# A change to a kernel

A Trainium2 kernel in raw Bass. Each change is traced through the code before it is run; then its result is given, and at the end why.

## The inputs

From the reference program:

~~~python
D_MODEL = 1024
BATCH = 1
SEQ = 256
DEPTH = 1
N_MEM = 256
N_HEADS_A = 8
HEAD_DIM_A = 64
WIDTH_A = N_HEADS_A * HEAD_DIM_A
DILATED_PATTERNS = ((128, 1), (512, 4), (2048, 16))
N_HEADS_B = 8
QK_NOPE_DIM = 64
QK_ROPE_DIM = 32
V_DIM_B = 64
WIDTH_B = N_HEADS_B * V_DIM_B
Q_LORA_RANK = 256
KV_LORA_RANK = 128
ROPE_THETA = 10000.0
MIX_WIDTH = WIDTH_A + WIDTH_B
IN_PROJ_WIDTH = 3 * WIDTH_A + Q_LORA_RANK + KV_LORA_RANK + QK_ROPE_DIM
NUM_BUCKETS = 32
MAX_DISTANCE = 1024
N_HEADS_MEM = 4
HEAD_DIM_MEM = D_MODEL // N_HEADS_MEM
N_EXPERTS = 32
TOP_K = 4
D_EXPERT = D_MODEL
SWIGLU_LIMIT = 7.0
SWIGLU_ALPHA = 1.702
EXPERT_BLOCK = 256
Q_BLOCK = 128
EPS = 1e-6
NEG_INF = -1e30
kernel_name = "hybrid_dilated_mla_moe_encoder"
_drawn_inputs = setup_inputs
def setup_inputs(seed: int = 0) -> dict:
    key = jax.random.key(seed)
    ks = jax.random.split(key, 32)
    f32 = jnp.float32
    L = DEPTH
    def nrm(k, shape, scale):
        return jax.random.normal(k, shape, f32) * scale
    def gain(k, shape):
        return 1.0 + 0.05 * jax.random.normal(k, shape, f32)
    x = nrm(ks[0], (BATCH, SEQ, D_MODEL), 1.0)
    mem = nrm(ks[1], (BATCH, N_MEM, D_MODEL), 1.0)
    positions = (jnp.arange(SEQ, dtype=jnp.int32)[None, :]
                 + jax.random.randint(ks[2], (BATCH, 1), 0, 1024, dtype=jnp.int32))
    return {
        "x": x,
        "mem": mem,
        "positions": positions,
        "g_mix": gain(ks[3], (L, D_MODEL)),
        "w_in": nrm(ks[4], (L, D_MODEL, IN_PROJ_WIDTH), D_MODEL ** -0.5),
        "g_q_a": gain(ks[5], (L, Q_LORA_RANK)),
        "w_q_b": nrm(ks[6], (L, Q_LORA_RANK, N_HEADS_B * (QK_NOPE_DIM + QK_ROPE_DIM)), Q_LORA_RANK ** -0.5),
        "g_kv_a": gain(ks[7], (L, KV_LORA_RANK)),
        "w_kv_b": nrm(ks[8], (L, KV_LORA_RANK, N_HEADS_B * (QK_NOPE_DIM + V_DIM_B)), KV_LORA_RANK ** -0.5),
        "rel_bias": nrm(ks[9], (NUM_BUCKETS, N_HEADS_A), 0.5),
        "g_out_a": gain(ks[10], (L, WIDTH_A)),
        "g_out_b": gain(ks[11], (L, WIDTH_B)),
        "w_o": nrm(ks[12], (L, MIX_WIDTH, D_MODEL), MIX_WIDTH ** -0.5),
        "g_xattn": gain(ks[13], (L, D_MODEL)),
        "g_mem": gain(ks[14], (L, D_MODEL)),
        "w_mq": nrm(ks[15], (L, D_MODEL, D_MODEL), D_MODEL ** -0.5),
        "w_mkv": nrm(ks[16], (L, D_MODEL, 2 * D_MODEL), D_MODEL ** -0.5),
        "w_mo": nrm(ks[17], (L, D_MODEL, D_MODEL), D_MODEL ** -0.5),
        "g_moe": gain(ks[18], (L, D_MODEL)),
        "w_router": nrm(ks[19], (L, D_MODEL, N_EXPERTS), D_MODEL ** -0.5),
        "b_router": nrm(ks[20], (L, N_EXPERTS), 0.01),
        "w_gate_up": nrm(ks[21], (L, N_EXPERTS, D_MODEL, 2 * D_EXPERT), D_MODEL ** -0.5),
        "b_gate_up": nrm(ks[22], (L, N_EXPERTS, 2 * D_EXPERT), 0.02),
        "w_down": nrm(ks[23], (L, N_EXPERTS, D_EXPERT, D_MODEL), D_EXPERT ** -0.5),
        "b_down": nrm(ks[24], (L, N_EXPERTS, D_MODEL), 0.02),
        "g_final": gain(ks[25], (D_MODEL,)),
    }
def setup_inputs(seed=0):
    import zlib
    import numpy as np
    out = dict(_drawn_inputs(seed))
    spreads = {}
    factors = {'g_xattn': 3.959, 'g_mem': 2.746, 'b_gate_up': 6.829, 'b_down': 7.861, 'b_router': 3.597}
    for name, (base, spread) in spreads.items():
        noise = np.random.default_rng([zlib.crc32(name.encode()), seed]).standard_normal(out[name].shape)
        drawn = base * np.exp(spread * noise) if base else spread * noise
        out[name] = __import__('jax').numpy.asarray(drawn.astype(out[name].dtype))
    for name, factor in factors.items():
        out[name] = (out[name] * factor).astype(out[name].dtype)
    return out
~~~

## The kernel

This version passes the check below. Parts that the changes do not touch are left out, as marked.

~~~python
import concourse.bass as bass
from concourse import mybir
from contextlib import ExitStack
import numpy as np
P = 128
D = 1024
SEQ = 256
TT = SEQ // P
KC = D // P
HEADS, DH = 8, 64
WA = HEADS * DH
QL, KVL = 256, 128
ROPE, NOPE = 32, 64
DQB = NOPE + ROPE
ZW = 3 * WA + QL + KVL + ROPE
ZN = ZW // 4
MH, MDH = 4, 256
NB = 32
# ... lines 19 to 32 left out
NORMS = ("x", "mem", "z", "o", "h", "h2", "f")
MEANS = {"x": 1, "mem": 2, "z": 3, "o": 4, "h": 5, "h2": 6, "f": 8}
# ... lines 35 to 40 left out
ORDER = list(range(15, 0, -1)) + [0] + list(range(17, 32))
STEPS = [-1e9] + [1 - FROM[b + 1] for b in range(14, 0, -1)] + [0] + [FROM[b - 16] for b in range(17, 32)]
C_ID = 0
# ... lines 44 to 51 left out
G_MIX, G_X, G_MEM, G_MOE, G_OUT, G_QA, G_KVA = 0, 8, 16, 24, 32, 40, 42
G_END = 43
FRONT = 64
EXTRA = 512
def shape_constants():
    c, logm = np.zeros((P, C_END), np.float32), np.zeros((P, TT * SEQ), np.float32)
    p = np.arange(P)
    c[:, C_ID:C_ID + P] = np.eye(P)
    for t in range(TT):
        off = np.arange(SEQ)[None, :] - (t * P + p)[:, None]
        n = sum(((off % d == 0) & (np.abs(off) <= w // 2)).astype(int) for w, d in PATTERNS)
        logm[:, t * SEQ:(t + 1) * SEQ] = np.where(n > 0, np.log(np.maximum(n, 1)), -1e30)
    c[:, C_UP:C_UP + P] = p[:, None] < p[None, :]
    c[:, C_IOTA:C_IOTA + SEQ] = np.arange(SEQ)[None, :]
    c[:, C_EXP:C_EXP + NE] = np.arange(NE)[None, :]
    c[:, C_STEP] = (STEPS + [1e9])[0:NB] * (P // NB)
    c[:, C_FREQ:C_FREQ + ROPE // 2] = np.float32(10000.0) ** (-np.arange(0, ROPE, 2, dtype=np.float32) / ROPE)
# ... lines 69 to 75 stand in the diff
    i32, u32 = mybir.dt.int32, mybir.dt.uint32
    ALU = mybir.AluOpType
    ACT = mybir.ActivationFunctionType
    X = mybir.AxisListType.X
    ctx = ExitStack()
    with ctx:
# ... lines 82 to 87 left out
        gain = work[:, FRONT - G_END:FRONT]
# ... lines 89 to 103 left out
        def prob_area(lo, n):
            return region(7, lo, n)
        def spl(ap, t):
            return ap.rearrange("p (t d) -> p t d", t=t)
# ... lines 108 to 123 left out
        def over(ap, shape):
            return ap.to_broadcast(shape)
        ident = cst[:, C_ID:C_ID + P]
# ... lines 127 to 132 left out
        v_b = spl(region(0, 3072, TT * WA), TT)
        wmo = spl(ring[:, 8 * SLOT:8 * SLOT + KC * D], KC)
        def wmkv(k):
            return region((2, 3, 4, 5)[k // 2], k % 2 * 2 * D, 2 * D)
        wo = spl(ring[:, 2 * SLOT:2 * SLOT + KC * D], KC)
        wmq = spl(ring[:, 4 * SLOT:4 * SLOT + KC * D], KC)
# ... lines 139 to 144 stand in the diff
        rope_t = region(6, 3328, 4 * HEADS * ROPE // 2)
        square_s = spl(region(6, 2560, 2 * SEQ), 2)
        square_sum = spl(region(6, 3072, 2 * SEQ), 2)
# ... lines 148 to 150 left out
        nT = spl(nT_flat, KC)
        oT = oT_m = nT
# ... lines 153 to 177 left out
        score = [prob_area(i * 1024, 1024).rearrange("p (g t k) -> p g t k", g=2, t=TT) for i in range(NSET)]
        probT = region(6, 0, 2048).rearrange("p (j g m q) -> p j g m q", j=2, g=2, m=TT)
        warm = prob_area(2816, 256).bitcast(bf16)
        square_early = prob_area(0, TT * D)
        prob_m = spl(prob_area(0, NL * SEQ), NL)
        probT_m = prob_area(1024, 2 * TT * SEQ).rearrange("p (j m q) -> p j m q", j=2, m=TT)
# ... lines 184 to 186 left out
        log_m = prob_area(3072, TT * SEQ)
        posrow, posrow_i = prob_area(3584, SEQ), prob_area(3840, SEQ).bitcast(i32)
        quad = ctx.enter_context(nc.psum_tensor("quad", [P, 2048], f32))
        bank = [quad[:, 512 * i:512 * (i + 1)] for i in range(4)]
        y_banks = ctx.enter_context(nc.psum_tensor("y_banks", [P, 2048], f32))
        bank += [y_banks[:, 512 * i:512 * (i + 1)] for i in range(4)]
        score_banks = quad[:, :].rearrange("p (j g t k) -> p j g t k", j=2, g=2, t=TT)
        names = """
# ... lines 195 to 201 stand in the diff
            oT_ready osq_ready oss_pool ocol_mm ocol_read wo_mm h_ready h_sq
            hT_mm hTs_ready qm_mm qm_ready sm_mm mmax_ready em_ready pm_ready pmT_mm pmT_ready
            om_mm om_ready wm_mm h2_ready h2_sq h3T_mm h3T_ready rt_mm
# ... lines 205 to 209 left out
        S = {n: ctx.enter_context(nc.semaphore(n)) for n in names}
# ... lines 211 to 236 left out
        stats_of = {n: (st(16 * i, 4), st(16 * i + 4, 4), st(16 * i + 8, 4), st(16 * i + 12, 4))
# ... lines 238 to 247 left out
        nm8, dn8, mark = work[:, 0:8], work[:, 8:16], work[:, 16:20]
# ... lines 249 to 256 left out
        def _(sp):
            half_row = ZW // 2
            sp.dma_start(work[:, FRONT - G_END:FRONT + SEQ], xT[:, 0:G_END + SEQ]).then_inc(S["ld_first"], 16)
            sp.dma_start(win(0, half_row, ZW - half_row), w_in[0:P, half_row:ZW]).then_inc(S["ld_half"], 16)
            sp.dma_start(nT_flat[:, SEQ:KC // 2 * SEQ], xT[:, G_END + SEQ:G_END + KC // 2 * SEQ]).then_inc(S["ld_xT_lo"], 16)
            sp.dma_start(win(1), w_in[P:2 * P, :]).then_inc(ld_eighth[1], 16)
            sp.dma_start(nT_flat[:, KC // 2 * SEQ:KC * SEQ], xT[:, G_END + KC // 2 * SEQ:]).then_inc(S["ld_xT_hi"], 16)
            for k in range(2, KC):
                sp.dma_start(win(k), w_in[k * P:(k + 1) * P, :]).then_inc(ld_eighth[k], 16)
                if k == 2:
                    for t in range(TT):
                        sp.dma_start(h[:, t, :], x[t * P:(t + 1) * P, :]).then_inc(S["ld_x"], 16)
                if k == 3:
                    sp.dma_start(cst[:, :], consts).then_inc(S["ld_cst"], 16)
# ... lines 271 to 276 stand in the diff
                    sp.dma_start(wqb, w_q_b.rearrange("(c p) n -> p c n", p=P)).then_inc(S["ld_lora"], 16)
                    sp.dma_start(wkvb, w_kv_b).then_inc(S["ld_lora"], 16)
            wgu = w_gate_up.rearrange("e c p n -> c p e n")
            wdn = w_down.rearrange("e c p n -> c p e n")
            def load_chunk(j):
                e, c = divmod(j, NCH)
                src = wgu[c // 2, :, e, :] if c < NGU else wdn[0, :, e, :]
                sp.dma_start(slot(j), src[:, c % 2 * SLOT:(c % 2 + 1) * SLOT]).then_inc(ld_slot[j % NSLOT], 16)
            def load_quarter(j, q, landed):
                e, c = divmod(j, NCH)
# ... lines 287 to 292 left out
            sp.dma_start(wo, w_o.rearrange("(c p) n -> p c n", p=P)).then_inc(S["ld_wo"], 16)
# ... lines 294 to 323 left out
            def refill_in_quarters(j, lasts):
                e, c = divmod(j - NSLOT, NCH)
# ... lines 326 to 336 left out
            for e in range(LEAD, NE):
# ... lines 338 to 341 left out
                for j in range(e * NCH, (e + 1) * NCH):
# ... lines 343 to 346 left out
                    elif j in QUARTERED:
                        refill_in_quarters(j, lasts)
                    elif j in ld_tail:
# ... lines 350 to 352 left out
                    elif not pair_second(j):
# ... lines 354 to 365 left out
        def _(act):
            act.dma_start(win(0, 0, ZW // 2), w_in[0:P, 0:ZW // 2]).then_inc(ld_eighth[0], 16)
            act.wait_ge(S["ld_first"], 16)
            act.dma_start(poscol_i[:, :], pos_col).then_inc(S["ld_small"], 16)
            act.dma_start(posrow_i[:, :], pos.rearrange("(a n) -> a n", a=1).to_broadcast([P, SEQ])).then_inc(S["ld_small"], 16)
            act.dma_start(posk_i[:, :], posk).then_inc(S["ld_small"], 16)
            act.dma_start(relc[:, :], rel_cur).then_inc(S["ld_small"], 16)
            act.dma_start(relp[:, :], rel_prev).then_inc(S["ld_small"], 16)
            act.dma_start(brow, b_router.rearrange("(a n) -> a n", a=1).to_broadcast([P, NE])).then_inc(S["ld_small"], 16)
            def root(of, n):
                ms, y0 = stats_of[of][1][:, 0:n], stats_of[of][2][:, 0:n]
                act.wait_ge(S["ms_ready"], MEANS[of])
                act.activation(y0, ms, ACT.Sqrt).then_inc(S["root_ready"], 1)
            def fetch_table(i, func):
                act.activation(stat[:, 212 + i:213 + i], stats_of["x"][3][:, 0:1], func)
            for t in range(TT):
                act.wait_ge(S["ld_x"], 32)
                act.activation(spare[:, t * D:(t + 1) * D], h[:, t, :], ACT.Square,
                               accum_out=stats_of["x"][0][:, t:t + 1]).then_inc(S["x_sq"], 1)
            root("x", 2)
            act.wait_ge(S["ld_mem"], 16)
            for t in range(TT):
                act.activation(spare[:, t * D:(t + 1) * D], v_mem[:, t, :], ACT.Square,
                               accum_out=stats_of["mem"][0][:, t:t + 1]).then_inc(S["mem_sq"], 1)
# ... lines 390 to 400 stand in the diff
                act.activation(spare[:, t * 512:t * 512 + QL], z[:, t, 3 * WA:3 * WA + QL], ACT.Square,
                               accum_out=stats_of["z"][0][:, t:t + 1]).then_inc(S["z_sq"], 1)
                act.activation(spare[:, t * 512 + QL:t * 512 + QL + KVL], z[:, t, 3 * WA + QL:3 * WA + QL + KVL],
                               ACT.Square, accum_out=stats_of["z"][0][:, 2 + t:3 + t]).then_inc(S["z_sq"], 1)
            root("z", 4)
            def mem_keys(j, b):
                act.wait_ge(S["kT_mm"], j + 1)
                act.activation(kT_mem[:, 2 * j:2 * j + 2, :], spl(bank[b][:, :], 2), ACT.Copy).then_inc(S["kT_ready"], 1)
# ... lines 409 to 417 stand in the diff
                t, n = divmod(j, 2)
                act.activation(qb[:, t, n * 384:(n + 1) * 384], bank[j][:, 0:384], ACT.Copy,
                               scale=stats_of["z"][3][:, t:t + 1]).then_inc(S["qb_ready"], 1)
            for j in range(2):
                act.wait_ge(S["aT_mm"], j + 1)
                act.activation(qT_a[:, 2 * j:2 * j + 2, :], spl(bank[j][:, :], 2), ACT.Copy,
# ... lines 424 to 429 stand in the diff
                act.wait_ge(S["q96_mm"], j + 1)
                act.activation(qT96[0:DQB, 2 * j:2 * j + 2, :], spl(bank[j][0:DQB, :], 2), ACT.Copy,
                               scale=DQB ** -0.5).then_inc(S["q96_ready"], 1)
            for j in range(4):
                act.wait_ge(S["k96_mm"], j + 1)
                act.activation(kT96[0:DQB, 2 * j:2 * j + 2, :], spl(bank[4 + j][0:DQB, :], 2), ACT.Copy).then_inc(S["k96_ready"], 1)
            def exponentials(c):
# ... lines 437 to 439 left out
                for g in range(2):
                    for t in range(TT):
                        u = 4 * c + 2 * g + t
                        src = score[c % NSET][:, g, t, :] if c < 4 else score_banks[:, c % 2, g, t, :]
                        ins = act.activation(score[c % NSET][:, g, t, :], src, ACT.Exp, bias=nmax[:, u:u + 1],
                                             scale=-1.0 if c < 4 else 1.0, accum_out=den[:, u:u + 1])
                ins.then_inc(S["e_ready"], 1)
            def transposed(c):
# ... lines 448 to 450 left out
                act.activation(probT[:, c % 2, 0, :, :], spl(bank[4][:, :], 2), ACT.Copy).then_inc(S["pT_act"], 1)
            def pair_out(c):
                act.wait_ge(S["pv_mm"], c + 1)
                o = bank[PV_BANKS[c]][:, 0:SEQ]
                act.activation(oT[:, c, :], o, ACT.Copy, scale=gain[:, G_OUT + c:G_OUT + c + 1]).then_inc(S["oT_ready"], 1)
# ... lines 456 to 470 left out
            for t in range(TT):
                act.wait_ge(S["h_ready"], 3 * t + 5)
                act.activation(square_early[:, t * D:(t + 1) * D], h[:, t, :], ACT.Square,
                               accum_out=stats_of["h"][0][:, t:t + 1]).then_inc(S["h_sq"], 1)
            root("h", 2)
            fetch_table(1, ACT.Exp)
            for j in range(4):
                act.wait_ge(S["qm_mm"], j + 1)
                act.activation(qT_m[:, 2 * j:2 * j + 2, :], spl(bank[4 + j][:, :], 2), ACT.Copy,
                               scale=MDH ** -0.5).then_inc(S["qm_ready"], 1)
            def mem_transposed(v):
# ... lines 482 to 484 left out
                act.activation(probT_m[:, v % 2, :, :], spl(bank[2 + v % 2][:, :], 2), ACT.Copy).then_inc(S["pmT_ready"], 1)
            def mem_out(v):
                act.wait_ge(S["om_mm"], v + 1)
                act.activation(oT_m[:, 2 * v:2 * v + 2, :], spl(bank[4 + v % 2][:, :], 2), ACT.Copy).then_inc(S["om_ready"], 1)
            act.wait_ge(S["rs_ready"], SCALES["h"])
            for u in range(MH * TT):
# ... lines 491 to 493 left out
                act.activation(prob_m[:, u % NL, :], bank[(0, 1, 6, 7)[u % 4]][:, 0:SEQ], ACT.Exp, bias=nm8[:, u:u + 1],
                               scale=stats_of["h"][3][:, u % TT:u % TT + 1],
# ... lines 496 to 504 left out
            def half_squared(t, n):
                act.wait_ge(S["h2_ready"], 2 * t + n + 1)
                act.activation(square_late[n], h[:, t, n * 512:(n + 1) * 512], ACT.Square, scale=D ** -0.5,
                               accum_out=stats_of["h2"][0][:, 2 * t + n:2 * t + n + 1]).then_inc(S["h2_sq"], 1)
            def token_root(t):
                act.wait_ge(S["ms_ready"], MEANS["h2"] + t)
                act.activation(stats_of["h2"][2][:, t:t + 1], stats_of["h2"][1][:, t:t + 1], ACT.Sqrt).then_inc(S["root_ready"], 1)
# ... lines 512 to 515 left out
            def gathered_copy(w):
                act.wait_ge(S["gathered"], w + 1)
                act.activation(xg_s, bank[2][:, :], ACT.Copy).then_inc(S["xg_copied"], 1)
# ... lines 519 to 524 left out
            for i in range(2):
                act.activation(xg_s[:, 256 * i:256 * (i + 1)], bank[2][:, 256 * i:256 * (i + 1)], ACT.Copy).then_inc(S["xg_copied"], 1)
            act.wait_ge(S["gtT_mm"], 1)
            act.activation(gT, bank[3][0:NE, 0:SEQ], ACT.Copy).then_inc(S["gtT_ready"], 1)
            act.wait_ge(S["counts_ready"], 1)
            items = act.value_load(items_i[0:1, :], min_val=NE, max_val=NITEM - 1)
            with act.Fori(0, items) as w:
                act.wait_ge(S["gate_ready"], w + 1)
                act.activation(sig_s, gate_s, ACT.Sigmoid, scale=ALPHA).then_inc(S["sig_ready"], 1)
                gathered_copy(w + 1)
                act.wait_ge(S["hid_mm"], w + 1)
                for i in range(2):
                    act.activation(hT[:, 256 * i:256 * (i + 1)], bank[2][:, 256 * i:256 * (i + 1)], ACT.Copy).then_inc(S["hid_ready"], 1)
                act.wait_ge(S["chunks_used"], w * NCH + NCH)
                act.wait_ge(S["scattered"], w + 1)
                act.activation(o_s, bank[3][:, :], ACT.Copy).then_inc(S["out_copied"], 1)
                act.wait_ge(S["gsel_mm"], w + 1)
                act.activation(gsel, bank[2][:, 0:TT * P], ACT.Copy).then_inc(S["gsel_ready"], 1)
            fetch_table(4, ACT.Sqrt)
            ss, ms, y0, rs = stats_of["f"]
            act.wait_ge(S["y_done"], 1)
            act.activation(spare[:, 0:512], bank[4][:, :], ACT.Square, scale=D ** -0.5,
                           accum_out=ss[:, 0:1]).then_inc(S["f_sq"], 1)
            act.wait_ge(S["y_done"], 2)
            act.activation(col_area(0, D), y_banks[:, D:2 * D], ACT.Square, scale=D ** -0.5,
                           accum_out=ss[:, 2:3]).then_inc(S["f_sq"], 1)
            root("f", 2)
            act.wait_ge(S["rs_ready"], SCALES["f"])
# ... lines 553 to 558 stand in the diff
                    if c % 4 > 1:
                        pool.wait_ge(S["oss_pool"], sums_through(c - 1))
                    pool.tensor_tensor(square_sum[:, c // 4, :], square_sum[:, c // 4, :], square_s[:, c % 2, :],
# ... lines 562 to 569 left out
        def _(dve):
# ... lines 571 to 575 left out
            def mean_square(of, n, width):
                ss, ms = stats_of[of][0][:, 0:n], stats_of[of][1][:, 0:n]
                dve.tensor_scalar(ms, ss, 1.0 / width, EPS, ALU.mult, ALU.add).then_inc(S["ms_ready"], 1)
            def refine(of, n):
                ms, y0, rs = (a[:, 0:n] for a in stats_of[of][1:4])
# ... lines 581 to 586 left out
                link(dve.tensor_tensor(rs, nw, y0, ALU.mult))
                return rs
            def with_gain(dst, src, col, n, m):
                return dve.tensor_tensor(dst, src, over(gain[:, col:col + n].unsqueeze(2), [P, n, m]), ALU.mult)
            dve.memset(warm, 0.0).then_inc(S["warm_ready"], 1)
            dve.wait_ge(S["ld_first"], 16)
            for k in range(KC):
# ... lines 594 to 597 left out
                dve.tensor_scalar(nT[:, k, :], nT[:, k, :], gain[:, G_MIX + k:G_MIX + k + 1], None, ALU.mult).then_inc(S["xT_ready"], 1)
            dve.wait_ge(S["x_sq"], 2)
# ... lines 600 to 605 left out
            def bucket_steps(half_no):
                n = SEQ // 8
                keys = posk_f[:, half_no * n:(half_no + 1) * n]
                dve.scalar_tensor_tensor(steps[half_no], over(keys.unsqueeze(2), [P, n, SEQ]), cst[:, C_STEP:C_STEP + 1],
                                         over(posrow[:, :].unsqueeze(1), [P, n, SEQ]), ALU.subtract,
                                         ALU.is_ge).then_inc(S["steps_ready"], 1)
            rs = refine("x", 2)
            dve.tensor_copy(mark[:, 3:4], rs[:, 0:1]).then_inc(S["rs_ready"], 1)
# ... lines 614 to 619 left out
            link(dve.tensor_scalar(cnt_t, ang, float(1 / (2 * np.pi)), magic, ALU.mult, ALU.add))
            link(dve.tensor_scalar(cnt_t, cnt_t, -magic, None, ALU.add))
            c1 = 6.28125
            c2 = float(np.float32(np.round((2 * np.pi - c1) * 2 ** 21) / 2 ** 21))
            c3 = float(2 * np.pi - c1 - c2)
# ... lines 625 to 629 left out
            dve.tensor_scalar(red, red, -1.0, float(np.pi / 2), ALU.mult, ALU.add).then_inc(S["trig_in"], 1)
# ... lines 631 to 640 left out
            link(dve.tensor_copy(up_bf[:, :], cst[:, C_UP:C_UP + P]))
            dve.memset(ones_bf, 1.0).then_inc(S["ones_ready"], 1)
            bucket_steps(0)
# ... lines 644 to 663 stand in the diff
            dve.tensor_scalar(ms[:, 2:4], ss[:, 2:4], 1.0 / KVL, EPS, ALU.mult, ALU.add).then_inc(S["ms_ready"], 1)
            rs = refine("z", 4)
            dve.tensor_copy(mark[:, 0:1], rs[:, 0:1]).then_inc(S["rs_ready"], 1)
            bucket_steps(1)
            for j in range(4):
                t, n = divmod(j, 2)
# ... lines 670 to 673 left out
                r = rs[:, 2 + t:3 + t]
# ... lines 675 to 679 left out
            def rotary():
                dve.wait_ge(S["sin_ready"], 1)
                sin_c, cos_c = trig[:, 0:32], trig[:, 32:64]
                for t in range(TT):
                    dve.wait_ge(S["qb_ready"], 4)
                    qh = qb[:, t, :].rearrange("p (h n) -> p h n", h=HEADS)
                    kz = z[:, t, ZW - ROPE:ZW].unsqueeze(1)
                    kd = k96[:, t, :].rearrange("p (h n) -> p h n", h=HEADS)
                    for src, nh, base in ((qh, HEADS, NOPE), (kz, 1, 0)):
                        a, b = src[:, :, base:base + half], src[:, :, base + half:base + ROPE]
                        cb = over(cos_c[:, t * half:(t + 1) * half].unsqueeze(1), [P, nh, half])
                        sbc = over(sin_c[:, t * half:(t + 1) * half].unsqueeze(1), [P, nh, half])
# ... lines 692 to 699 left out
                        else:
                            full = [P, HEADS, half]
                            dve.tensor_tensor(kd[:, :, NOPE:NOPE + half], over(tm[0], full), over(tm[1], full), ALU.subtract)
                            dve.tensor_tensor(kd[:, :, NOPE + half:DQB], over(tm[2], full), over(tm[3], full),
# ... lines 704 to 712 left out
            def add_counts(hf, t):
# ... lines 714 to 716 left out
                dve.tensor_tensor(part_of, part_of, over(log_m[:, lo:lo + P].unsqueeze(1), [P, HEADS, P]),
# ... lines 718 to 727 left out
                add_counts(1, t)
            dve.wait_ge(S["counts_in"], 4)
            def score_minima(c):
# ... lines 731 to 736 stand in the diff
                        ins = dve.tensor_tensor_reduce(score[c % NSET][:, g, t, :], score_banks[:, c % 2, g, t, :],
                                                       bias[:, t, 2 * c + g, :], 1.0, 3.0e38, ALU.add, ALU.min,
                                                       nmax[:, u:u + 1])
# ... lines 740 to 744 left out
            def normalise(c):
# ... lines 746 to 749 left out
                dve.tensor_tensor(e4, e4, over(r4.unsqueeze(2), [P, 4, SEQ]), ALU.mult).then_inc(S["p_ready"], 1)
# ... lines 751 to 755 left out
            for i in range(NPAIR + 2):
                if i < 4:
                    score_minima(i)
                elif i < NPAIR:
# ... lines 760 to 765 left out
            dve.tensor_scalar(stats_of["o"][1], bank[7][:, 0:4], 1.0 / WA, EPS, ALU.mult, ALU.add).then_inc(S["ms_ready"], 1)
            dve.wait_ge(S["ms_ready"], MEANS["o"])
            dve.tensor_copy(mark[:, 1:2], stats_of["o"][1][:, 0:1]).then_inc(S["ocol_read"], 1)
            rs = refine("o", 4)
            def mixed_gained(t, b):
                dve.wait_ge(S["hT_mm"], 2 * t + b + 1)
                with_gain(hT_s[:, 4 * b:4 * b + 4, t * P:(t + 1) * P], spl(bank[2 * t + b][:, :], 4),
                          G_X + 4 * b, 4, P).then_inc(S["hTs_ready"], 1)
            for i, j in enumerate(WO_ORDER):
# ... lines 775 to 784 left out
                dve.scalar_tensor_tensor(hs, bank[WO_BANKS[j]][:, :], rs[:, 2 * t + g:2 * t + g + 1], hs,
# ... lines 786 to 789 left out
            rs = refine("h", 2)
            dve.tensor_copy(mark[:, 2:3], rs[:, 0:1]).then_inc(S["rs_ready"], 1)
# ... lines 792 to 820 left out
            def token_rs(t):
                ss, ms, y0, rs = stats_of["h2"]
# ... lines 823 to 830 left out
                dve.tensor_tensor(rs[:, t:t + 1], nw, y0[:, t:t + 1], ALU.mult).then_inc(S["rs_ready"], 1)
# ... lines 832 to 843 left out
            def choose(e, off):
                for t in range(TT):
                    dve.tensor_scalar(pick[:, t, :], cst[:, bass.ds(off + C_IOTA, BLK)], place_e[:, t, bass.ds(e, 1)],
                                      stats_of["h2"][3][:, t:t + 1], ALU.is_equal, ALU.mult).then_inc(S["pick_ready"], 1)
            def choose_bias(e):
                dve.tensor_copy(bsel[0:96, :], over(cst[0:96, bass.ds(e + C_MOD, 1)], [96, BLK])).then_inc(S["bsel_ready"], 1)
            def columns_out(src, c, n):
                halves = gain[:, G_MOE:G_MOE + KC].rearrange("p (n c) -> p c n", n=2)[:, c:c + n, :]
                cols = [a[:, c * P:(c + n) * P].rearrange("p (c n s) -> p c n s", c=n, n=2) for a in (xgT, src)]
                dve.tensor_tensor(cols[0], cols[1], over(halves.unsqueeze(3), [P, n, 2, BLK]), ALU.mult).then_inc(S["xg_ready"], 1)
# ... lines 854 to 950 left out
            ss, ms, y0, rs = stats_of["f"]
            def out_scaled(t, n):
                dve.scalar_tensor_tensor(h[:, t, n * 512:(n + 1) * 512], bank[4 + 2 * t + n][:, :], rs[:, t:t + 1],
# ... lines 954 to 962 left out
            rs = refine("f", 2)
            dve.tensor_copy(mark[:, 0:1], rs[:, 0:1]).then_inc(S["rs_ready"], 1)
# ... lines 965 to 969 left out
        def _(pe):
            mm = pe.matmul
            pe.wait_ge(S["warm_ready"], 1)
            for i in range(9):
                mm(bank[7][:, :], warm[:, 0:P], warm[:, :], start=True, stop=True)
            for k in range(KC):
                pe.wait_ge(S["xT_ready"], k + 1)
                pe.wait_ge(ld_eighth[k], 16)
                for t, n in ([(t, n) for n in range(4) for t in range(TT)] if k == 0 else
                             [(t, n) for t in range(TT) for n in range(4)]):
                    if k == 0 and (t, n) == (0, 2):
                        pe.wait_ge(S["ld_half"], 16)
                    ins = mm(bank[4 * t + n][:, 0:ZN], nT[:, k, t * P:(t + 1) * P], win(k, n * ZN, ZN),
# ... lines 983 to 1009 stand in the diff
                if c % 2:
                    ins.then_inc(S["kT_mm"], 1)
            def mem_values_in(t, banks):
                for n in range(2):
                    for k in range(KC):
# ... lines 1015 to 1023 stand in the diff
                    for k in range(2):
                        ins = mm(bank[2 * t + n][:, 0:384], znT[:, k, t * P:(t + 1) * P], wqb[:, k, n * 384:(n + 1) * 384],
                                 start=(k == 0), stop=(k == 1))
                    ins.then_inc(S["qb_mm"], 1)
            pe.wait_ge(S["kT_ready"], 2)
            for t in range(TT):
                for n in range(2):
                    mm(bank[4 + 2 * t + n][:, :], znT[:, 2, t * P:(t + 1) * P], wkvb[:, n * 512:(n + 1) * 512],
                       start=True, stop=True).then_inc(S["kvb_mm"], 1)
            for c in range(8):
                if c % 2 == 0:
                    pe.wait_ge(S["qb_ready"], c // 2 + 1)
                for t in range(TT):
                    ins = pe.transpose(bank[c // 2][:, c % 2 * SEQ + t * P:c % 2 * SEQ + (t + 1) * P],
                                       z[:, t, c * P:(c + 1) * P], ident)
                if c % 2:
                    ins.then_inc(S["aT_mm"], 1)
            def bias_fill(f):
# ... lines 1042 to 1044 left out
                for k in range(4):
                    ins = mm(bank[f % 4][:, 96 * k:96 * (k + 1)], steps[hf][:, 4 * c + k, t * P:(t + 1) * P], delta4[:, :],
# ... lines 1047 to 1049 left out
            mem_keys(4, 4)
# ... lines 1051 to 1055 left out
            for c in range(5, 8):
                for k in range(KC):
                    ins = mm(bank[2 + c // 2][:, c % 2 * SEQ:(c % 2 + 1) * SEQ], wmkv(k)[:, c * P:(c + 1) * P], nT[:, k, :],
# ... lines 1059 to 1065 left out
            for n in range(2):
                for k in range(KC):
                    ins = mm(bank[6 + n][:, :], nT[:, k, 0:P], wmkv(k)[:, D + n * 512:D + (n + 1) * 512],
# ... lines 1069 to 1076 left out
            for src, first, done in ((qb, 0, S["q96_mm"]), (k96, 4, S["k96_mm"])):
                if first:
                    pe.wait_ge(S["kT_ready"], 4)
                    pe.wait_ge(S["v_ready"], 2)
# ... lines 1081 to 1127 left out
            def late_values(n, ks):
                if ks[0] == 0:
                    pe.wait_ge(S["v_ready"], n + 2)
# ... lines 1131 to 1176 left out
            for j in WO_ORDER[2:]:
                if j == 2:
                    pe.wait_ge(S["oT_ready"], 8)
                if j == 3:
                    pe.wait_ge(S["oss_pool"], sums_through(NPAIR - 1))
                    pe.wait_ge(S["osq_ready"], NPAIR)
                    for tt in range(TT):
                        for a in range(2):
                            ins = mm(bank[7][:, 2 * tt + a:2 * tt + a + 1], square_sum[:, a, tt * P:(tt + 1) * P], one[:, :],
# ... lines 1186 to 1206 left out
            for c in range(3, KC):
                mem_queries(c, range(KC))
            def mem_scores(u):
# ... lines 1210 to 1215 stand in the diff
                    pe.wait_ge(S["em_ready"], u - 3)
                for j in range(2):
                    c = 2 * hd + j
                    ins = mm(bank[(0, 1, 6, 7)[u % 4]][:, 0:SEQ], qT_m[:, c, t * P:(t + 1) * P], kT_mem[:, c, :],
                             start=(j == 0), stop=(j == 1))
                ins.then_inc(S["sm_mm"], 1)
            def mem_probs(hd):
# ... lines 1223 to 1225 left out
                for t in range(TT):
                    for m in range(TT):
                        ins = pe.transpose(bank[2 + hd % 2][:, m * SEQ + t * P:m * SEQ + (t + 1) * P],
                                           prob_m[:, (2 * hd + t) % NL, m * P:(m + 1) * P], ident)
                ins.then_inc(S["pmT_mm"], 1)
            def mem_values(hd):
# ... lines 1232 to 1234 left out
                for j in range(2):
                    for m in range(TT):
                        c = 2 * hd + j
                        ins = mm(bank[4 + hd % 2][:, j * SEQ:(j + 1) * SEQ], v_mem[:, m, c * P:(c + 1) * P],
# ... lines 1239 to 1252 left out
            def memory_out(j, ks):
                t, n = divmod(j, 2)
                for k in ks:
                    if j == 0 and k == KC - 2:
                        pe.wait_ge(S["om_ready"], MH)
                    ins = mm(bank[(0, 1, 6, 7)[j]][:, :], oT_m[:, k, t * P:(t + 1) * P],
                             wmo[:, k, n * 512:(n + 1) * 512], start=(k == 0), stop=(k == KC - 1))
                return ins
            def columns(t, b):
                pe.wait_ge(S["h2_ready"], 2 * t + b + 1)
                for c in range(4 * b, 4 * b + 4):
                    ins = pe.transpose(bank[2 + 2 * t + b][:, c % 4 * P:(c % 4 + 1) * P], h[:, t, c * P:(c + 1) * P], ident)
                ins.then_inc(S["h3T_mm"], 1)
            def router(t, b):
                pe.wait_ge(S["h3T_ready"], 2 * t + b + 1)
                for k in range(4 * b, 4 * b + 4):
                    ins = mm(bank[t][:, 0:NE], h3T[t][:, k, :], wr[:, k, :], start=(k == 0), stop=(k == KC - 1))
# ... lines 1270 to 1297 left out
            mm(bank[3][:, 64:96], ones_bf[:, :], mask_bf[:, 1, :], start=False, stop=True).then_inc(S["rank_mm"], 1)
# ... lines 1299 to 1331 left out
            def item(w, j):
# ... lines 1333 to 1375 left out
                for t in range(TT):
                    ins = pe.transpose(bank[2][:, t * P:(t + 1) * P], gtok[:, t, :, :].rearrange("p n s -> p (n s)"), ident)
# ... lines 1378 to 1385 left out
            for i in range(2):
                pe.wait_ge(S["xg_copied"], i + 1)
                for c in range(2 * i, 2 * i + 2):
                    ins = pe.transpose(bank[3 - i][:, c * P:(c + 1) * P], xg_s[:, c * P:(c + 1) * P], ident)
# ... lines 1390 to 1392 left out
            for t in range(TT):
                ins = pe.transpose(bank[3][0:NE, t * P:(t + 1) * P], gates_e[:, t, :], ident)
# ... lines 1395 to 1397 left out
            def down_biases():
                pe.wait_ge(S["gtT_ready"], 1)
                pe.wait_ge(S["ld_late"], 64)
                for t in range(TT):
                    for n in range(2):
                        ins = mm(bank[4 + 2 * t + n][:, :], gT[:, t * P:(t + 1) * P], bdn[:, n * 512:(n + 1) * 512],
# ... lines 1404 to 1415 left out
def kernel(x, mem, positions, g_mix, w_in, g_q_a, w_q_b, g_kv_a, w_kv_b, rel_bias, g_out_a, g_out_b, w_o,
# ... lines 1417 to 1420 left out
    def cols(g):
        return np.asarray(g).reshape(-1, P).T
    def by_partition(w, chunks):
        w = np.asarray(w)
        return w.reshape(NE, chunks, -1, P, w.shape[-1]).transpose(0, 1, 3, 2, 4).reshape(NE, chunks, P, -1)
    def by_column(a):
        return a.T.reshape(KC, P, SEQ).transpose(1, 0, 2).reshape(P, KC * SEQ)
    pos = np.ascontiguousarray(np.asarray(positions)[0])
    rel = np.asarray(rel_bias)
    rel_cur = np.concatenate([rel[ORDER], rel[:1]])
    rel_prev = np.concatenate([np.zeros((1, HEADS), rel.dtype), rel[ORDER]])
    consts, log_counts = shape_constants()
# ... lines 1433 to 1439 stand in the diff
        "rel_cur": np.tile(rel_cur, (P // NB, 1)), "rel_prev": np.tile(rel_prev, (P // NB, 1)),
        "w_o": w_o[0], "w_mq": w_mq[0], "w_mkv": w_mkv[0], "w_mo": w_mo[0],
# ... lines 1442 to 1446 left out
    for name, a in ins.items():
        a = np.ascontiguousarray(a)
# ... lines 1449 to 1451 left out
    encoder_kernel(nc, *args)
    r = run_bass_kernel_spmd(nc, [arrays], core_ids=[0])
    return r.results[0]["out"].reshape(1, SEQ, D)
~~~

## The check

Each version is built for the chip and then run in the instruction-level simulator with its race detector on. The run must end, and the outputs must be finite and agree with the reference within bounds. A version can fail by a data race, a semaphore race, a deadlock, NaN or inf, wrong values, a read of memory that it has not written, or a refusal by the build. The simulator fills memory that was never written with NaN and refuses most reads of bytes that still belong to an earlier tile.

## Change 1, to the kernel above

~~~diff
--- before.py
+++ after.py
@@ -69,7 +69,7 @@
     c[:, C_MOD:C_MOD + NE] = (p % NE)[:, None] == np.arange(NE)[None, :]
     c[:, C_ITEM:C_ITEM + NITEM] = np.arange(NITEM)[None, :]
     return c, logm
-def encoder_kernel(nc, x, xT, mem, pos, pos_col, posk, consts, log_counts, w_in, w_q_b, w_kv_b, rel_cur, rel_prev, w_o,
+def encoder_kernel(nc, x, xT, mem, memT, pos, pos_col, posk, consts, log_counts, w_in, w_q_b, w_kv_b, rel_cur, rel_prev, w_o,
                    w_mq, w_mkv, w_mo, w_router, b_router, w_gate_up, b_gate_up, w_down, b_down,
                    g_final, out):
     f32, bf16 = mybir.dt.float32, mybir.dt.bfloat16
@@ -139,6 +139,7 @@
         kT_flat = region(10, 0, KC * SEQ)
         kT_mem = spl(kT_flat, KC)
         v_mem = spl(region(10, 2048, TT * D), TT)
+        memT_flat, mem_row = kT_flat, prob_area(2304, SEQ)
         wqb = spl(region(6, 0, 2 * HEADS * DQB), 2)
         wkvb = region(6, 1536, HEADS * (NOPE + DH))
         znT = spl(region(6, 2560, 3 * SEQ), 3)
@@ -195,7 +196,7 @@
             ends_ready ms_ready root_ready rs_ready
             warm_ready ld_x ld_first ld_xT_lo ld_xT_hi ld_half ld_mem ld_cst ld_small ld_lora ld_wo ld_wmq ld_wmo ld_wr ld_late st_out
             vec_chain
-            x_sq xT_ready z_mm z_act z_vec mem_sq memn_ready mT_mm mT_ready
+            x_sq xT_ready xT_used ld_memT mem_row mem_row_out kT_scaled z_mm z_act z_vec mem_sq mem_rs mT_ready
             trig_in sin_ready ones_ready zT_mm zT_ready z_sq qb_mm qb_ready kvb_mm
             kvb_ready kT_mm kT_ready v_mm v_ready aT_mm qTa_ready kTa_ready steps_ready bias_mm bias_ev counts_in
             ropek_ready q96_mm q96_ready k96_mm k96_ready s_mm s_read e_ready p_ready pT_mm pT_act pT_vec pv_mm
@@ -271,6 +272,8 @@
                     sp.dma_start(log_m, log_counts).then_inc(S["ld_cst"], 16)
                 if k == 4:
                     sp.dma_start(v_mem, mem.rearrange("(t p) d -> p t d", p=P)).then_inc(S["ld_mem"], 16)
+                if k == 5:
+                    sp.dma_start(memT_flat, memT).then_inc(S["ld_memT"], 16)
             for k in range(KC):
                 sp.dma_start(wmkv(k), w_mkv[k * P:(k + 1) * P, :]).then_inc(ld_mkv[k], 16)
                 if k == 1:
@@ -390,11 +393,24 @@
             root("mem", 2)
             act.wait_ge(S["trig_in"], 1)
             act.activation(trig[:, 0:64], trig[:, 64:128], ACT.Sin).then_inc(S["sin_ready"], 1)
+            def mem_columns(k):
+                if k < KC - 1:
+                    act.wait_ge(S["xT_used"], k + 1)
+                else:
+                    act.wait_ge(S["z_mm"], 8)
+                act.activation(nT[:, k, :], memT_flat[:, k * SEQ:(k + 1) * SEQ], ACT.Copy,
+                               scale=gain[:, G_MEM + k:G_MEM + k + 1]).then_inc(S["mT_ready"], 1)
+            act.wait_ge(S["ld_memT"], 16)
+            for k in range(KC - 2):
+                mem_columns(k)
             act.wait_ge(S["rs_ready"], SCALES["x"])
             for i in range(0, 8, 2):
                 act.wait_ge(S["z_mm"], i + 1)
                 act.activation(z[:, i // 4, (i % 4) * ZN:(i % 4 + 1) * ZN], bank[i][:, 0:ZN], ACT.Copy,
                                scale=stats_of["x"][3][:, i // 4:i // 4 + 1]).then_inc(S["z_act"], 1)
+                if i == 0:
+                    mem_columns(KC - 2)
+            mem_columns(KC - 1)
             act.wait_ge(S["z_act"], 4)
             act.wait_ge(S["z_vec"], 4)
             for t in range(TT):
@@ -409,9 +425,10 @@
             def mem_values_out(j, b):
                 act.wait_ge(S["v_mm"], j + 1)
                 t, n = divmod(j, 2)
-                act.activation(v_mem[:, t, n * 512:(n + 1) * 512], bank[b][:, :], ACT.Copy).then_inc(S["v_ready"], 1)
-            mem_keys(0, 6)
-            mem_keys(1, 7)
+                act.activation(v_mem[:, t, n * 512:(n + 1) * 512], bank[b][:, :], ACT.Copy,
+                               scale=stats_of["mem"][3][:, t:t + 1]).then_inc(S["v_ready"], 1)
+            mem_keys(0, 4)
+            mem_keys(1, 5)
             act.wait_ge(S["rs_ready"], SCALES["z"])
             for j in range(4):
                 act.wait_ge(S["qb_mm"], j + 1)
@@ -424,6 +441,7 @@
                                scale=-DH ** -0.5).then_inc(S["qTa_ready"], 1)
             mem_keys(2, 4)
             mem_keys(3, 5)
+            act.wait_ge(S["mem_rs"], 1)
             mem_values_out(0, 6)
             mem_values_out(1, 7)
             for j in range(4):
@@ -553,6 +571,11 @@
             act.activation(h[:, 0, 512:D], bank[5][:, :], ACT.Copy, scale=rs[:, 0:1]).then_inc(S["f_scaled"], 1)
         @block.gpsimd
         def _(pool):
+            pool.wait_ge(S["mem_row_out"], 1)
+            for j in range(4):
+                pool.wait_ge(S["kT_ready"], j + 1)
+                pool.tensor_tensor(kT_mem[:, 2 * j:2 * j + 2, :], kT_mem[:, 2 * j:2 * j + 2, :],
+                                   over(mem_row.unsqueeze(1), [P, 2, SEQ]), ALU.mult).then_inc(S["kT_scaled"], 1)
             for c in range(NPAIR):
                 if c % 4:
                     pool.wait_ge(S["osq_ready"], c + 1)
@@ -644,20 +667,16 @@
             dve.wait_ge(S["mem_sq"], 2)
             mean_square("mem", 2, D)
             rs = refine("mem", 2)
-            for t in range(TT):
-                dve.tensor_scalar(v_mem[:, t, :], v_mem[:, t, :], rs[:, t:t + 1], None, ALU.mult).then_inc(S["memn_ready"], 1)
+            dve.tensor_copy(mark[:, 1:2], rs[:, 0:1]).then_inc(S["mem_rs"], 1)
             for i in range(1, 8, 2):
                 dve.wait_ge(S["z_mm"], i + 1)
                 dve.tensor_scalar(z[:, i // 4, (i % 4) * ZN:(i % 4 + 1) * ZN], bank[i][:, 0:ZN],
                                   stats_of["x"][3][:, i // 4:i // 4 + 1], None, ALU.mult).then_inc(S["z_vec"], 1)
-            for i in range(2 * TT):
-                b, t = divmod(i, TT)
-                dve.wait_ge(S["mT_mm"], i + 1)
-                with_gain(nT[:, 4 * b:4 * b + 4, t * P:(t + 1) * P], spl(bank[2 * t + b][:, :], 4),
-                          G_MEM + 4 * b, 4, P).then_inc(S["mT_ready"], 1)
             dve.wait_ge(S["zT_mm"], 1)
-            with_gain(znT[:, 0:2, :], spl(bank[4][:, :], 2), G_QA, 2, SEQ).then_inc(S["zT_ready"], 1)
-            with_gain(znT[:, 2:3, :], spl(bank[5][:, 0:SEQ], 1), G_KVA, 1, SEQ).then_inc(S["zT_ready"], 1)
+            with_gain(znT[:, 0:2, :], spl(bank[6][:, :], 2), G_QA, 2, SEQ).then_inc(S["zT_ready"], 1)
+            with_gain(znT[:, 2:3, :], spl(bank[7][:, 0:SEQ], 1), G_KVA, 1, SEQ).then_inc(S["zT_ready"], 1)
+            dve.wait_ge(S["mem_row"], 1)
+            dve.tensor_copy(mem_row, bank[7][:, SEQ:2 * SEQ]).then_inc(S["mem_row_out"], 1)
             dve.wait_ge(S["z_sq"], 4)
             ss, ms = stats_of["z"][0:2]
             dve.tensor_scalar(ms[:, 0:2], ss[:, 0:2], 1.0 / QL, EPS, ALU.mult, ALU.add)
@@ -731,6 +750,8 @@
                 dve.wait_ge(S["s_mm"], c + 1)
                 if c >= NSET:
                     dve.wait_ge(S["pT_mm"], c - 2)
+                if c == 2:
+                    dve.wait_ge(S["kT_scaled"], 4)
                 for g in range(2):
                     for t in range(TT):
                         u = 4 * c + 2 * g + t
@@ -983,27 +1004,27 @@
                              start=(k == 0), stop=(k == KC - 1))
                     if k == KC - 1:
                         ins.then_inc(S["z_mm"], 1)
+                    elif (t, n) == (TT - 1, 3):
+                        ins.then_inc(S["xT_used"], 1)
             pe.wait_ge(S["ld_cst"], 32)
-            pe.wait_ge(S["z_act"], 2)
-            pe.wait_ge(S["z_vec"], 2)
-            pe.wait_ge(S["memn_ready"], TT)
-            for b in range(2):
+            def latent_columns():
+                pe.wait_ge(S["z_act"], 4)
+                pe.wait_ge(S["z_vec"], 4)
+                for c in range(3):
+                    for t in range(TT):
+                        ins = pe.transpose(bank[6 + c // 2][:, c % 2 * SEQ + t * P:c % 2 * SEQ + (t + 1) * P],
+                                           z[:, t, 3 * WA + c * P:3 * WA + (c + 1) * P], ident)
+                ins.then_inc(S["zT_mm"], 1)
+            def memory_row():
+                pe.wait_ge(S["mem_rs"], 1)
                 for t in range(TT):
-                    for c in range(4 * b, 4 * b + 4):
-                        ins = pe.transpose(bank[2 * t + b][:, c % 4 * P:(c % 4 + 1) * P], v_mem[:, t, c * P:(c + 1) * P], ident)
-                    ins.then_inc(S["mT_mm"], 1)
-            pe.wait_ge(S["z_act"], 4)
-            pe.wait_ge(S["z_vec"], 4)
-            for c in range(3):
-                for t in range(TT):
-                    ins = pe.transpose(bank[4 + c // 2][:, c % 2 * SEQ + t * P:c % 2 * SEQ + (t + 1) * P],
-                                       z[:, t, 3 * WA + c * P:3 * WA + (c + 1) * P], ident)
-            ins.then_inc(S["zT_mm"], 1)
+                    ins = mm(bank[7][:, SEQ + t * P:SEQ + (t + 1) * P], over(stats_of["mem"][3][:, t:t + 1], [P, P]), ident,
+                             start=True, stop=True)
+                ins.then_inc(S["mem_row"], 1)
             def mem_keys(c, b):
                 for k in range(KC):
                     if c == 0:
-                        if k % 4 == 0:
-                            pe.wait_ge(S["mT_ready"], k // 2 + 2)
+                        pe.wait_ge(S["mT_ready"], k + 1)
                         pe.wait_ge(ld_mkv[k], 16)
                     ins = mm(bank[b][:, c % 2 * SEQ:(c % 2 + 1) * SEQ], wmkv(k)[:, c * P:(c + 1) * P], nT[:, k, :],
                              start=(k == 0), stop=(k == KC - 1))
@@ -1015,9 +1036,15 @@
                         ins = mm(bank[banks[n]][:, :], nT[:, k, t * P:(t + 1) * P], wmkv(k)[:, D + n * 512:D + (n + 1) * 512],
                                  start=(k == 0), stop=(k == KC - 1))
                     ins.then_inc(S["v_mm"], 1)
+            pe.wait_ge(S["z_act"], 3)
+            pe.wait_ge(S["z_vec"], 3)
             for c in range(4):
-                mem_keys(c, 6 + c // 2)
+                mem_keys(c, 4 + c // 2)
+                if c == 0:
+                    latent_columns()
+                    memory_row()
             pe.wait_ge(S["zT_ready"], 2)
+            pe.wait_ge(S["mem_row_out"], 1)
             pe.wait_ge(S["ld_lora"], 32)
             for t in range(TT):
                 for n in range(2):
@@ -1210,6 +1237,8 @@
                 hd, t = divmod(u, TT)
                 if u < MH:
                     pe.wait_ge(S["qm_ready"], u + 1 if u >= 2 else hd + 1)
+                if u == 0:
+                    pe.wait_ge(S["kT_scaled"], 4)
                 if u in (2, 3):
                     pe.wait_ge(S["qm_ready"], 4)
                 if u >= 4:
@@ -1433,7 +1462,7 @@
     gains = np.concatenate([cols(g_mix), cols(g_xattn), cols(g_mem), cols(g_moe), cols(g_out_a),
                             cols(g_out_b), cols(g_q_a), cols(g_kv_a)], axis=1)
     ins = {
-        "x": np.asarray(x)[0], "xT": np.concatenate([gains, by_column(np.asarray(x)[0])], axis=1), "mem": np.asarray(mem)[0], "pos": pos, "pos_col": pos.reshape(TT, P).T,
+        "x": np.asarray(x)[0], "xT": np.concatenate([gains, by_column(np.asarray(x)[0])], axis=1), "mem": np.asarray(mem)[0], "memT": by_column(np.asarray(mem)[0]), "pos": pos, "pos_col": pos.reshape(TT, P).T,
         "posk": np.repeat(pos.reshape(SEQ // 4, 4).T, NB, axis=0),
         "consts": consts, "log_counts": log_counts,
         "w_in": w_in[0], "w_q_b": w_q_b[0], "w_kv_b": w_kv_b[0],
~~~

### Trace

1. The diff, hunk by hunk.
- Signature: new DRAM input `memT`.
- `memT_flat` aliases `kT_flat` (region 10, 0..2048); `mem_row` is `prob_area(2304, SEQ)`, elements 2304..2560.
- Semaphores: adds `xT_used ld_memT mem_row mem_row_out kT_scaled mem_rs`; drops `memn_ready mT_mm`.
- SP: DMA of `memT` into `memT_flat` at k == 5.
- ACT: `mem_columns(k)` copies `memT_flat` into `nT[:, k, :]` with gain; values scaled by `stats_of["mem"][3]`; `mem_keys(0, 4)`, `(1, 5)`; wait on `mem_rs`.
- Pool: scales `kT_mem` by `mem_row`.
- DVE: drops the `v_mem` scaling and the transposed copies; `znT` from banks 6, 7; copies bank 7 columns 256..512 to `mem_row`; waits `kT_scaled` at c == 2.
- PE: `xT_used`; `latent_columns` into banks 6, 7; `memory_row` into bank 7; keys c = 0..3 into banks 4, 5; new waits.
- Host: `memT = by_column(mem)`.

2. ACT overwrites `nT[:, k, :]`: has PE finished reading it? The last matmul of trip k is (t, n) = (1, 3) in both loop orders, and it carries `xT_used` for k = 0..6, values 1..7. The Trainium skill, "TensorE: Matmul & The Clock Gate", states that matmuls start and end in program order. `mem_columns(0)` waits 1, `(5)` waits 6, `(6)` waits 7, `(7)` waits `z_mm` 8. PE's z loop waits on nothing from ACT, so no cycle forms. `mT_ready` counts 1..8 in k order, matching PE's `k + 1`. DVE's earlier write of `nT` precedes PE's read through `xT_ready`.

3. `memT_flat` shares bytes with `kT_mem`. ACT's `mem_keys(0, 4)` writes `kT_mem[:, 0:2]` after `kT_mm` 1, posted at c = 1, after PE waited `mT_ready` 8 during c = 0. All eight reads of `memT_flat` are complete. The DMA has `ld_memT` to itself and ACT waits 16. The definition of `region`, and any other early user of region 10, is left out.

4. Banks 4 and 5 for the keys. In the z loop bank i holds z block i. `z_act` 3 covers banks 0, 2, 4; `z_vec` 3 covers 1, 3, 5. Both waits precede `mem_keys(0, 4)`. `latent_columns` waits 4 and 4 before banks 6 and 7. The transposes into bank 6 between c = 0 and c = 1 touch no open group: c = 0 ended with `stop`, and c = 1 clears only bits and writes columns 256..512. The kvb matmuls into banks 4..7 follow `kT_ready` 2, `zT_ready` 2 and `mem_row_out` 1, so reuse there is ordered.

5. Bank 7, the new pair of writers. `latent_columns` at c = 2 writes `bank[7][:, 0:256]` (t = 0: 0..128, t = 1: 128..256) and the last transpose posts `zT_mm` 1. PE then runs `memory_row`: `pe.wait_ge(S["mem_rs"], 1)`, two matmuls into `bank[7][:, 256:384]` and `[:, 384:512]`, all 128 partitions, then `mem_row` 1.
DVE: `dve.wait_ge(S["zT_mm"], 1)`, `with_gain` from `bank[6]`, then `with_gain(znT[:, 2:3, :], spl(bank[7][:, 0:SEQ], 1), ...)`, and only afterwards `dve.wait_ge(S["mem_row"], 1)`.
Is DVE's read of bank 7 columns 0..256 ordered against PE's writes to columns 256..512? From PE's side: `mem_rs` is posted by DVE before its z loop, long before the read, so it orders nothing here; `zT_ready` 2 is waited only after the whole c loop. From DVE's side: the read is guarded by `zT_mm` alone, which fires before the `memory_row` matmuls; the `mem_row` wait comes one instruction too late for it. Neither direction has an edge. The Trainium skill, "PSUM — Partial Sum Buffer", states that two engines on one bank and quadrant collide even at disjoint columns, and that PSUM is to be guarded by bank, not by address. Both accesses cover all four quadrants of bank 7. In time, the two small matmuls probably finish while DVE reads bank 6, but no semaphore guarantees this. This is an unordered PE write and DVE read of one bank.

6. The removed code for comparison. There `bank[5][:, 0:SEQ]` was read by DVE while PE went on to banks 6 and 7, different banks. The new layout is what puts a second PE write into the bank under DVE's read.

7. The operand of `memory_row`. `over(stats_of["mem"][3][:, t:t + 1], [P, P])` is the stationary operand, fp32 in SBUF with step 0 on the free dimension; the product gives out[m, n] = rs[n, t], so every partition holds the row of token scales. The Trainium skill does not say whether a zero step is refused for a stationary operand, so a build refusal stays possible. Is rs written? `refine` ends in `link(...)`, whose body is left out; `mem_rs` rides on the following `tensor_copy`, which reads rs. The bits cleared by `start=True` do not alter the transposed data in columns 0..256.

8. `mem_row` at 2304..2560 of the probability area. `score[i]` spans i·1024; `c >= NSET` waiting `pT_mm` c − 2 and the new wait at c == 2 fit NSET = 3, whose value is left out. `score[2]` = 2048..3072 is first written by `score_minima(2)`, after `kT_scaled` 4. `warm` starts at 2816 and `log_m` at 3072, clear of it. The placement of `steps`, `spare` and `bias` is left out, so an overlap with `mem_row` cannot be excluded or shown.

9. Pool. Operands `kT_mem` and `mem_row` are SBUF, legal for GpSimd. Trip j waits `kT_ready` j + 1: j = 0 after `mem_keys(0, 4)`, j = 3 after `mem_keys(3, 5)`; the trips touch disjoint columns. PE reads `kT_mem` at u == 0 behind `kT_scaled` 4. `kT_ready` 4 arrives before the attention scores, so DVE's wait at c == 2 can be met.

10. Deadlock around the new waits. `mem_rs` needs `mem_sq` 2 and ACT's `root("mem", 2)`, both ahead of `mem_columns`. `rs_ready` for x is posted early by DVE. DVE's `mem_row` wait needs PE past `mT_ready` 8 and `z_act` 4, which ACT posts before its own `z_vec` wait; `z_sq` 4 follows without DVE's later work. The chain resolves.

11. Removed waits. `memn_ready` ordered DVE's scaling of `v_mem` before PE's transposes, both removed; for ACT's squares of `v_mem` before its overwrite, `mem_rs` implies `mem_sq` 2, and ACT waits it before `mem_values_out(0, 6)`. The qb matmuls into banks 0..3 follow `z_act` 4 and `z_vec` 4. Values: keys are (mem·g)·W scaled per token column, values scaled per token partition by `rs[:, t]`, which equals the norm applied before the product.

12. Weighing. The arithmetic, counts and aliasing close on printed lines. The one gap is step 5: on every schedule the `memory_row` matmuls into bank 7 and DVE's `with_gain` read of `bank[7][:, 0:SEQ]` lack an ordering edge. A refusal of the broadcast stationary operand would come earlier but rests on nothing printed. If the detector flags only true overlap in time, the run may slip through. The forecast is a PSUM bank conflict on bank 7, reported as a data race.

Verdict before the run: it fails with a data race (chance of passing: 30 in 100).

### Result

The version failed with a data race.

~~~text
PsumBankConflict: PSUM bank conflict (core 0): DVE READ(y_banks) and the earlier PE WRITE(y_banks) both use PSUM bank 7, partitions 0-31, and nothing orders them: the earlier instruction is PE instruction #89 and engine DVE is only synchronized with PE instructions through #87.
Prior Instruction I-2467 :  PE Matmult out=[dt.float32@y_banks_set+1920:[[2048, 128], [1, 128]]] in=[dt.float32@cst_set:[[641, 128], [1, 128]], dt.float32@stat_set+29:[[218, 128], [0, 128]]] start_tensor_calc=True stop_tensor_calc=True tile_size=(128, 128) tile_position=(0, 0)  update:S[mem_row]++1
Current Instruction I-1521 : DVE TensorTensor out=[dt.float32@ring_set+27648:[[49152, 128], [1, 256]]] in=[dt.float32@y_banks_set+1536:[[2048, 128], [1, 256]], dt.float32@work_set+63:[[4672, 128], [1, 1], [0, 256]]] op=AluOpType.mult  update:S[zT_ready]++1
~~~

## Trying a fix

Step 5 found it. PE instruction #89, the second `memory_row` matmul, posts `mem_row`; DVE's I-1521, the `G_KVA` `with_gain`, reads bank 7 synchronized only through #87, the transpose posting `zT_mm`. The existing `mem_row` wait must precede that read.

~~~diff
--- before.py
+++ after.py
@@ -675,6 +675,6 @@
             dve.wait_ge(S["zT_mm"], 1)
             with_gain(znT[:, 0:2, :], spl(bank[6][:, :], 2), G_QA, 2, SEQ).then_inc(S["zT_ready"], 1)
+            dve.wait_ge(S["mem_row"], 1)
             with_gain(znT[:, 2:3, :], spl(bank[7][:, 0:SEQ], 1), G_KVA, 1, SEQ).then_inc(S["zT_ready"], 1)
-            dve.wait_ge(S["mem_row"], 1)
             dve.tensor_copy(mem_row, bank[7][:, SEQ:2 * SEQ]).then_inc(S["mem_row_out"], 1)
             dve.wait_ge(S["z_sq"], 4)
~~~

Both DVE reads of bank 7 now follow both `memory_row` matmuls, and PE's next writes there wait for `zT_ready` 2 and `mem_row_out` 1. No cycle forms: PE posts `mem_row` after key column 0, before it waits for `zT_ready`. Counts are unchanged. The remaining risk is a second fault hidden by the first, such as an overlap of `mem_row` with a left-out use of its area. A pass is likely. Chance of passing: 80 in 100.

The patched version passed the check.

The run confirms that moving the `mem_row` wait ahead of the `G_KVA` read cures the fault, and no second fault showed; the patched version was not run on a chip. The change is kept whole. What is given up is the permission for that read to overlap the `memory_row` matmuls, an overlap that the bank rule forbids. The read of bank 6 stays free to overlap them.

## Why change 1 failed

The deciding rule comes from the Trainium skill, "PSUM — Partial Sum Buffer": two engines must not use one bank and quadrant unordered, even at disjoint columns. Before the change, DVE read `bank[5][:, 0:SEQ]` while PE went on to banks 6 and 7.

On a chip (not run), the same page says an overlap in time raises `PSUM_COLLISION` and can return wrong data to the reader; only timing would keep these accesses apart.

The trace in hindsight. Step 5 decided it. Two side remarks elsewhere go too far, and neither touches the verdict. Step 2 says that PE's z loop waits on nothing from ACT, but it waits on `ld_eighth[0]`, whose DMA ACT issues as its first printed instruction, ahead of `act.wait_ge(S["ld_first"], 16)`, so still no cycle forms. Step 12 says that the aliasing closes on printed lines, but steps 3 and 8 leave it open on left-out lines.

The result settles step 7's doubt: the build accepted the zero-step operand. It also settles step 12's doubt, since the message objects to missing order, not to overlap in time. Steps 3, 7 and 8 rested on left-out lines (`region`, `link`, NSET, the placement of `steps`, `spare` and `bias`), and step 5's remark on timing was a guess. The patched version keeps those places unchanged and passed, so the simulator found no fault there. The trace named no second fault.

To carry over. When a change packs a new matmul output into unused columns of a PSUM bank, list every other engine's access to that bank in the 32-partition quadrants that the new output covers, and check that semaphores order each one, directly or through a chain, before or after the new write. A wait placed before only the reader of the new columns leaves the reader of the old columns unordered, unless something else orders it.
